# A change to a kernel

A Trainium2 kernel in raw Bass. Each change is traced through the code before it is run; then its result is given, and at the end why.

## The inputs

From the reference program:

~~~python
D_MODEL = 1024
BATCH = 1
SEQ = 128
DEPTH = 2
DEC_BATCH = 1
DEC_SEQ = 256
PAST_LEN = 128
GRID_W = 64
N_A_LAYERS = (DEPTH + 1) // 2
N_C_LAYERS = DEPTH // 2
MIX_W = D_MODEL
A_W = MIX_W // 2
HD_A = 64
H_A = A_W // HD_A
W_LORA = 64
A_LORA = 64
G_LORA = 128
A_COLS = 3 * A_W + 2 * W_LORA + 2 * A_LORA + G_LORA
B_W = MIX_W - A_W
H_B = 4
GD_B = B_W // H_B
CHUNK = 128
AB_COLS = A_COLS + 2 * B_W
CONV_W = 31
CONV_HALF = CONV_W // 2
N_KEYS = 128
N_EXPERTS = N_KEYS * N_KEYS
PEER_HEADS = 8
PEER_TOPK = 16
D_QUERY = 256
D_HALF = D_QUERY // 2
PEER_BLOCK = 128
EPS = 1e-6
LN_EPS = 1e-5
GN_EPS = 64e-5
kernel_name = 'hybrid_rwkv7_gmlp_conformer_peer_dit_step'
~~~

The reference program's inputs, by name, type and shape:

~~~text
x_prompt: float32 [1, 128, 1024]
x_sample: float32 [1, 256, 1024]
state_rwkv: float32 [1, 1, 2, 8, 64, 64]
c: float32 [1, 1024]
c_ctx: float32 [1024]
w_mod: float32 [2, 1024, 6144]
b_mod: float32 [2, 6144]
norm1: float32 [2, 1024]
norm2: float32 [2, 1024]
norm_f: float32 [1024]
w_in_ab: float32 [1, 1024, 2944]
mu_a: float32 [1, 1920]
w0: float32 [1, 2, 512]
w2: float32 [1, 2, 64, 512]
a0: float32 [1, 2, 512]
a2: float32 [1, 2, 64, 512]
g2: float32 [1, 128, 512]
k_k: float32 [1, 512]
k_a: float32 [1, 512]
r_k: float32 [1, 512]
lnx_g: float32 [1, 512]
lnx_b: float32 [1, 512]
lnv_g: float32 [1, 512]
lnv_b: float32 [1, 512]
w_s: float32 [1, 4, 128, 128]
b_s: float32 [1, 4, 128]
w_out_ab: float32 [1, 1024, 1024]
w_pw1: float32 [1, 1024, 2048]
b_pw1: float32 [1, 2048]
conv_k: float32 [1, 31, 1024]
conv_b: float32 [1, 1024]
lnc_g: float32 [1, 1024]
lnc_b: float32 [1, 1024]
w_pw2: float32 [1, 1024, 1024]
b_pw2: float32 [1, 1024]
w_query: float32 [2, 1024, 2048]
sub_keys: float32 [2, 2, 128, 128]
expert_u: float32 [2, 16384, 1024]
expert_v: float32 [2, 16384, 1024]
~~~

## The kernel

This version passes the check below. Parts that the changes do not touch are left out, as marked.

~~~python
from contextlib import ExitStack
import numpy as np
import concourse.bass as bass
from concourse import mybir
P = 128
D = 1024
DC = D // P
T_CTX, T_LAT = 128, 256
T = T_CTX + T_LAT
GROUPS = ((0, T_CTX), (T_CTX, T))
A_W = 512
HEAD = 64
# ... lines 13 to 17 left out
TS = T + 1
# ... lines 19 to 25 left out
TAP_STEP, TAP_ROUND = 4, 4
# ... lines 27 to 41 left out
F16 = mybir.dt.float16
# ... lines 43 to 48 stand in the diff
    ("ident", 128), ("mean_d", 128), ("iota", 128), ("zeros", 128), ("b_mod", 96), ("norm1", 16), ("norm2", 16),
    ("norm_f", 8), ("b_pw1", 16), ("conv_k", 8 * CONV_W), ("conv_b", 8), ("lnc_g", 8), ("lnc_b", 8), ("b_pw2", 8),
    ("sk", 2 * 2 * P), ("cvec", 16), ("sel", 4),
# ... lines 52 to 58 stand in the diff
]
def offsets(entries):
    at, out = 0, {}
# ... lines 62 to 65 left out
SM, NSMALL = offsets(SMALL)
MX, NMIXER = offsets(MIXER)
# ... lines 68 to 91 left out
class Steps:
    def __init__(self, eng, sem):
        self.eng, self.sem, self.n = eng, sem, 0
    def mark(self, ins):
        self.n += 1
        ins.then_inc(self.sem, 1)
    def settle(self):
        self.eng.wait_ge(self.sem, self.n)
    def link(self, ins):
        self.mark(ins)
        self.settle()
# ... lines 103 to 146 left out
def build_trunk(nc, x_t, small_d, mixer_d, w_tiles, e_u, e_v, y_t, s_new):
    ctx = ExitStack()
    with ctx:
        def sb(name, cols, dt=F32):
            return ctx.enter_context(nc.sbuf_tensor(name, [P, cols], dt))
        def sem(name):
            return ctx.enter_context(nc.semaphore(name))
        x_sb = sb("x_sb", DC * T)
        x3 = x_sb[:, :].rearrange("p (c t) -> p c t", t=T)
# ... lines 156 to 158 left out
        scale = sb("scale", 2 * 2 * 16)
        epsb = sb("epsb", 4)
        iota_h = sb("iota_h", P, F16)
        IN_AT = 20032
        MROW = D
        ARENA = 44096 - NMIXER - DC * T - 4
        with ExitStack() as mixers:
            h_sb = mixers.enter_context(nc.sbuf_tensor("h_sb", [P, DC * T + 4], F32))
            smallm = mixers.enter_context(nc.sbuf_tensor("smallm", [P, NMIXER], F32))
            arena = mixers.enter_context(nc.sbuf_tensor("arena", [P, ARENA], F32))
        with ExitStack() as parts:
            parts.enter_context(nc.sbuf_tensor("before_parts", [P, DC * T + 4 + NMIXER + IN_AT], F32))
            in_split = parts.enter_context(nc.sbuf_tensor("in_split", [P, IN_SPLIT * 2 * D], F32R))
            in_h = parts.enter_context(nc.sbuf_tensor("in_h", [P, 2 * DC * T], F32R))
        assert IN_AT + IN_SPLIT * 2 * D + 2 * DC * T <= ARENA - MROW
        in_hp = in_h[:, :].rearrange("p (x c t) -> p x c t", x=2, t=T)
        h3 = h_sb[:, 0:DC * T].rearrange("p (c t) -> p c t", t=T)
        split = sb("split", SPLIT * 2 * D, F32R)
# ... lines 177 to 184 left out
        hot_g = sb("hot_g", GRP * 2 * JQ, F16)
        gate_sum = sb("gate_sum", GRP // 2 * JQ)
        QW = JQ * T
        gated = sb("gated", 2 * QW)
        bank = [ctx.enter_context(nc.psum_tensor("bank%d" % i, [P, 512], F32)) for i in range(8)]
        def sm(name, a=0, b=None):
            buf, at = (small, SM) if name in SM else (smallm, MX)
            o, n = at[name]
            return buf[:, o + a:o + (n if b is None else b)]
# ... lines 194 to 197 left out
        scale5 = scale[:, :].rearrange("p (l n c g) -> p l n c g", l=2, n=2, g=2)
# ... lines 199 to 221 left out
        pool_init = sem("pool_init")
# ... lines 223 to 226 left out
        mod_added = sem("mod_bias_added")
# ... lines 228 to 233 stand in the diff
        zs_ready = sem("z_shifted")
        act_ready = sem("act_inputs_ready")
# ... lines 236 to 241 stand in the diff
        ex_ready = sem("exps_ready")
# ... lines 243 to 246 left out
        lt_ready = sem("lt_ready")
# ... lines 248 to 253 stand in the diff
        gm_ev = sem("gmlp_mixed_evac")
        mix_ready = sem("mixer_input_ready")
        bonus_read = sem("bonus_read")
        conv_act = sem("conv_activated")
# ... lines 258 to 263 stand in the diff
        prod_ready = sem("conv_products_ready")
# ... lines 265 to 284 left out
        sq3 = ar(0, 3072).rearrange("p (c t) -> p c t", t=T)
        root = ar(3072, T)
        rstd = ar(3072 + T, T)
# ... lines 288 to 291 left out
        GM = ZP + A_CH * (TS + 2)
        gu = ar(GM, 4 * T).rearrange("p (c t) -> p c t", t=T)
        gv = ar(GM + 1536, 4 * T).rearrange("p (c t) -> p c t", t=T)
        gc = ar(GM + 3072, 4 * T).rearrange("p (c t) -> p c t", t=T)
        gs = ar(GM + 4608, 4 * T).rearrange("p (c t) -> p c t", t=T)
# ... lines 297 to 314 left out
        tmp1, tmp2, tmp3 = (c4(ar(lt_o + i * 1540, 1540)) for i in range(3))
        ysum = c4(take(1540))
        nkk = c4(take(1540))
# ... lines 318 to 327 left out
        CO = DC * NROW * ROWP
        acc = ar(CO, DC * T).rearrange("p (c t) -> p c t", t=T)
        acq = ar(CO + 3072, DC * T).rearrange("p (c t) -> p c t", t=T)
        accs = ar(CO + 6144, DC * T).rearrange("p (c t) -> p c t", t=T)
        lroot = ar(CO + 9216 + T, T)
        lrstd = ar(CO + 9216 + 2 * T, T)
# ... lines 334 to 361 left out
        both = take(4096)
# ... lines 363 to 382 left out
        def mod_bank(k):
# ... lines 384 to 389 stand in the diff
            return a[:, m, :].rearrange("p (r t) -> p r t", t=ROW)
        block = ctx.enter_context(nc.Block())
        @block.sync
        def _(sp):
            def put(n, src, free, count):
# ... lines 395 to 397 left out
                sp.dma_start(ring[:, sl * D:(sl + 1) * D], src).then_inc(w_land[sl], 16)
# ... lines 399 to 426 left out
            for c in (0, 4):
                sp.dma_start(x3[:, c:c + 4], xd[:, c:c + 4]).then_inc(s_x, 16)
# ... lines 429 to 436 left out
            for d in range(2):
                sp.dma_start(s_new[d].rearrange("q p i -> p q i"), sm("s0", d * 256, (d + 1) * 256)
                             .rearrange("p (q i) -> p q i", i=HEAD)).then_inc(s_out, 16)
# ... lines 440 to 448 left out
        def _(pool):
# ... lines 450 to 458 stand in the diff
                    r, p_ = (n0 + k) % RING, (e0 + k) % SPLIT
                    pool.wait_ge(hi_ready, val(i, 4, e0 + k + 1))
                    pool.tensor_tensor(split[:, (2 * p_ + 1) * D:(2 * p_ + 2) * D], ring[:, r * D:(r + 1) * D],
                                       split[:, 2 * p_ * D:(2 * p_ + 1) * D].bitcast(F32), ALU.subtract)\
# ... lines 463 to 473 left out
            for m in range(IN_CH):
                if m == 1:
                    for c in range(DC):
                        pool.wait_ge(in_h_hi, c + 1)
                        pool.tensor_tensor(in_hp[:, 1, c], h3[:, c], in_hp[:, 0, c].bitcast(F32), ALU.subtract)\
                            .then_inc(in_h_lo, 1)
                r, o = (POS["in"] + m) % RING * D, m % IN_SPLIT * 2 * D
                pool.wait_ge(in_hi, m + 1)
                pool.tensor_tensor(in_split[:, o + D:o + 2 * D], ring[:, r:r + D], in_split[:, o:o + D].bitcast(F32),
# ... lines 483 to 485 left out
            pool.memset(zc[:, :, :, :], 0.0).then_inc(pool_init, 1)
            for m in range(DC):
# ... lines 488 to 496 left out
                pool.tensor_tensor(acq[:, m, :], pr[:, 0], pr[:, 2], ALU.add).then_inc(pool_tap, 1)
            rests(1)
        @block.scalar
        def _(act):
            st = Steps(act, a_step)
            norm_n = [0]
# ... lines 503 to 508 left out
            def round_tile(l, e, it=None):
# ... lines 510 to 514 left out
                act.activation(split[:, 2 * p_ * D:(2 * p_ + 1) * D], ring[:, r * D:(r + 1) * D], ACT.Copy)\
                   .then_inc(hi_ready, 1)
            def in_round(m):
                n = POS["in"] + m
                act.wait_ge(w_land[n % RING], 16 * (n // RING + 1))
                o = m % IN_SPLIT * 2 * D
                act.activation(in_split[:, o:o + D], ring[:, n % RING * D:(n % RING + 1) * D], ACT.Copy)\
                   .then_inc(in_hi, 1)
            def norm_act(l, which, ready=None, count=None):
                u = norm_n[0]
                norm_n[0] += 1
                sq3, h3, root = norm_bufs(which)[:3]
                for c in range(DC):
                    if ready is not None:
# ... lines 529 to 535 stand in the diff
                if which < 2:
                    act.wait_ge(mod_ready, 2 * l + which + 1)
                    if (l, which) == (0, 0):
                        for m in range(IN_SPLIT):
                            in_round(m)
                    if which == 1 and l == 0:
                        act.wait_ge(s_out, 32)
                    if which == 1:
                        for e in range(EARLY):
                            round_tile(l, e)
                    for c in range(DC):
                        act.wait_ge(xn_ready, DC * u + c + 1)
                        a, b = GROUPS[1]
                        act.activation(h3[:, c, a:b], sq3[:, c, a:b], ACT.Identity,
                                       scale=scale5[:, l, which, c, 1:2],
                                       bias=mod4[:, l, 24 * which + c, 1:2]).then_inc(h_ready, 1)
                        if (l, which) == (0, 0):
                            act.wait_ge(h_ready, c + 1)
                            act.activation(in_hp[:, 0, c], h3[:, c], ACT.Copy).then_inc(in_h_hi, 1)
                        if which == 1:
                            act.wait_ge(h_ready, DC * (2 * l + 1) + c + 1)
                            act.activation(hp4[:, 0, c], ph[:, c], ACT.Copy).then_inc(hi_h, 1)
# ... lines 558 to 564 stand in the diff
                act.wait_ge(dense_used, dense(POS["in"] + m))
# ... lines 566 to 568 left out
                if m < A_CH:
                    st.mark(act.activation(zp[:, m, 1:1 + T_CTX], ps[:, 0:T_CTX], ACT.Copy))
                    act.activation(zp[:, m, 1 + LAT0:1 + TS], ps[:, T_CTX:T], ACT.Copy).then_inc(z_evac, 1)
                else:
                    dst = gu[:, m - 15, :] if m < 19 else gv[:, m - 19, :]
                    act.activation(dst, ps[:, 0:T], ACT.Copy).then_inc(z_evac, 1)
# ... lines 575 to 583 stand in the diff
            mod_evac(2)
# ... lines 585 to 587 left out
            act.activation(sg, zs[:, 14, :], ACT.Sigmoid).then_inc(act_ready, 1)
# ... lines 589 to 602 stand in the diff
                                   bias=sm("w0", 4 * d + p, 4 * d + p + 1)).then_inc(lw_ev, 1)
                    act.wait_ge(lw_mm, 8 * d + 2 * p + 2)
                    act.activation(tmp2[:, p, :], half_bank(p)[:, 0:TS], ACT.Sigmoid,
# ... lines 606 to 615 stand in the diff
                    if j in MOD_EVAC and dd == d:
# ... lines 617 to 642 left out
            act.wait_ge(st_in, 5)
            act.activation(gq, gy, ACT.Square).then_inc(act_ready, 1)
            for p in range(4):
                act.wait_ge(st_mm, 12 + p + 1)
                act.activation(gmean[:, p, :], bank[4 + p][:, 0:TS], ACT.Sqrt, bias=epsb[:, 2:3]).then_inc(st_rt, 1)
# ... lines 648 to 722 left out
            for m in range(8):
                act.wait_ge(dense_used, dense(POS["pw1"] + 2 * m + 1))
                act.activation(glug[:, m % 2, :], bank[2 * (m % 2) + 1][:, 0:T], ACT.Sigmoid,
                               bias=sm("b_pw1", 8 + m, 9 + m)).then_inc(glu_g, 1)
# ... lines 727 to 733 left out
                with act.Fori(0, POOL_TAPS // TAP_STEP) as it:
                    for t in range(TAP_STEP):
                        w = DVE_TAPS + t
                        act.activation(prod[:, m % 2, bass.ds(it * TAP_STEP + t, 1), :].rearrange(
                                           "p o (r t) -> p (o r) t", t=ROW),
                                       zc[:, m, :, bass.ds(it * TAP_STEP + w, ROW)], ACT.Copy,
                                       scale=small[:, bass.ds(it * (DC * TAP_STEP) + (SM["conv_k"][0] + DC * w + m),
                                                              1)]).then_inc(prod_ready, 1)
            mod_evac(10)
            for c in range(DC):
# ... lines 744 to 750 stand in the diff
                               bias=sm("lnc_b", c, c + 1)).then_inc(conv_act, 1)
            mod_evac(11)
            for m in range(8):
# ... lines 754 to 756 left out
                act.activation(pw2t[:, m % 2, :], bank[m % 4][:, 0:T], ACT.Identity,
                               bias=sm("b_pw2", m, m + 1)).then_inc(pw2_ev, 1)
# ... lines 759 to 762 left out
        def _(pe):
            norm_n = [0]
            def landed(n):
                pe.wait_ge(w_land[n % RING], 16 * (n // RING + 1))
            def wt(n, c):
                o = (n % RING) * D + c * P
                return ring[:, o:o + P]
            def norm_pe(which=0):
                sq3 = norm_bufs(which)[0]
                u = norm_n[0]
# ... lines 773 to 780 stand in the diff
                    if ready is not None:
# ... lines 782 to 784 left out
            hs = [h3[:, c, :] for c in range(DC)]
# ... lines 786 to 788 left out
            def mod_step(k, q):
                if q == 0:
# ... lines 791 to 794 left out
                    pe.matmul(mod_bank(k)[:, :], nil[:, 0:P], nil.unsqueeze(1).to_broadcast([P, 2, 2 * P]),
# ... lines 796 to 798 left out
                for c in (2 * q, 2 * q + 1):
                    n = POS["mod%d" % k] + c
                    for hf in range(2):
                        o = (n % RING) * D + hf * 512
                        g = 32 * (hf + 2 * (c % 2))
                        mm = pe.matmul(mod_bank(k)[g:g + 2, :], sil3[:, c, :], ring[:, o:o + 512],
                                       start=False, stop=True, skip_group_check=True)
# ... lines 806 to 818 left out
                mm.then_inc(row_mm, 1)
# ... lines 820 to 825 stand in the diff
                if m >= 4:
                    pe.wait_ge(z_evac, m - 3)
                pe.wait_ge(in_lo, m + 1)
                for c in range(DC):
                    if m == 0:
                        pe.wait_ge(in_h_lo, c + 1)
                    for x, y in PARTS:
                        o = (m % IN_SPLIT * 2 + x) * D + c * P
# ... lines 834 to 838 left out
            for g in range(4):
# ... lines 840 to 852 stand in the diff
                if g < 3:
# ... lines 854 to 860 stand in the diff
                    mm = pe.matmul(half_bank(g)[:, b * P:(b + 1) * P], gtok[:, g * T + b * P:g * T + (b + 1) * P],
                                   sm("w_sT", g * P, (g + 1) * P), start=False, stop=True, skip_group_check=True)
# ... lines 863 to 868 left out
                mod_step(3, q)
# ... lines 870 to 888 stand in the diff
                        if d == 0:
# ... lines 890 to 892 left out
                    pe.matmul(half_bank(p)[:, 0:TS], sm("a2", p * P, (p + 1) * P)[q], zs[q, 13, :], start=True,
# ... lines 894 to 905 left out
                eye = sm("eye64")
                for j, (dd, name, g, e) in enumerate(RW_JOBS):
# ... lines 908 to 922 left out
                    if name in ("X", "U", "S", "Y"):
                        s = g
                        for ci, (chain, c) in enumerate(SCAN[d][s]):
                            which = 0 if chain == "lat" else 1
                            g3, w0 = c // 2, (c % 2) * 4
# ... lines 928 to 1003 left out
            for p in range(4):
                pe.matmul(bank[p][:, 0:TS], sm("head_mean"), ysum[:, p, :], start=True, stop=True).then_inc(st_mm, 1)
            pe.wait_ge(act_ready, 8)
            for p in range(4):
                pe.matmul(bank[4 + p][:, 0:TS], sm("head_mean"), gq[:, p, :], start=True, stop=True)\
                  .then_inc(st_mm, 1)
# ... lines 1010 to 1016 stand in the diff
            pe.wait_ge(bonus_read, 4)
# ... lines 1018 to 1028 left out
                mm.then_inc(dense_used, 1)
            ys = [ya3[:, c * T:(c + 1) * T] for c in range(4)] + [yb[:, c, :] for c in range(4)]
# ... lines 1031 to 1036 stand in the diff
                def part(e, x, a, b):
                    o = (2 * ((E0 + e) % SPLIT) + x) * D
# ... lines 1039 to 1078 left out
                for first, uq, vq, gq_ in PHASES:
# ... lines 1080 to 1109 left out
                    def values(e, sl):
                        for b in range(3):
                            for hf in range(2):
                                for x, y in PARTS:
                                    mm = pe.matmul(bank[2 * b + hf][:, :], cp4[:, sl, x, b * P:(b + 1) * P],
                                                   part(e, y, hf * 512, (hf + 1) * 512), start=False, stop=True,
                                                   skip_group_check=True)
# ... lines 1117 to 1141 left out
                for c in range(DC):
# ... lines 1143 to 1146 left out
                                          sm("ident"))
# ... lines 1148 to 1153 stand in the diff
            pe.wait_ge(out_used, 16)
# ... lines 1155 to 1165 left out
                mm = mean(c)
# ... lines 1167 to 1174 stand in the diff
            mod_turn(11)
            for m in range(8):
                if m >= 4:
# ... lines 1178 to 1186 stand in the diff
            norm_n = [0]
            dve.sem_inc(mult_done, 2)
            dve.wait_ge(s_small, 16)
# ... lines 1190 to 1202 stand in the diff
                                                 ALU.mult, ALU.mult).then_inc(y_ready, 1)
                    return
                dve.wait_ge(mod_ready, 2 * l + which + 1)
                a, b = GROUPS[0]
                first = st.n
                for c in range(DC + 1):
                    if c < DC:
                        st.mark(dve.tensor_tensor(sq3[:, c, :], x3[:, c, :], rstd, ALU.mult))
                    if c >= 1:
                        dve.wait_ge(v_step, first + c)
                        dve.tensor_scalar(h3[:, c - 1, a:b], sq3[:, c - 1, a:b], scale5[:, l, which, c - 1, 0:1],
                                          mod4[:, l, 24 * which + c - 1, 0:1], ALU.mult, ALU.add)\
                           .then_inc(xn_ready, 1)
            def mod_add(k):
                dve.wait_ge(row_mm, k + 1)
                o = MOD_COL
                dve.tensor_tensor(modv[:, 16 * k:16 * k + 16].rearrange("p (c g) -> p c g", g=2),
                                  bank[7][:, o:o + 16].rearrange("p (c g) -> p c g", g=2),
                                  sm("b_mod", 8 * k, 8 * k + 8).unsqueeze(2).to_broadcast([P, 8, 2]), ALU.add)\
# ... lines 1222 to 1224 left out
                if k % 3 == 1:
                    dve.scalar_tensor_tensor(
# ... lines 1227 to 1232 stand in the diff
            dve.wait_ge(pool_init, 3)
            dve.wait_ge(s_mixer, 32)
            for m in range(A_CH):
                dve.wait_ge(z_evac, m + 1)
                t = zshift[:, m % 2, :]
                z = zp[:, m, 1:1 + TS]
                st.link(dve.tensor_tensor(t, zp[:, m, 0:TS], zp[:, m, 2:2 + TS], ALU.add))
                st.link(dve.scalar_tensor_tensor(t, t, 0.5, z, ALU.mult, ALU.subtract))
                dve.scalar_tensor_tensor(zs[:, m, :], t, sm("mu", m, m + 1), z, ALU.mult, ALU.add)\
                   .then_inc(zs_ready, 1)
# ... lines 1243 to 1252 stand in the diff
                if g == 2:
                    mod_add(2)
                dve.wait_ge(gm_mm, g + 1)
                dve.tensor_tensor(yb[:, g, :], gu[:, g, :], half_bank(g)[:, 0:T], ALU.mult).then_inc(gm_ev, 1)
            dve.wait_ge(zs_ready, A_CH)
            for p in range(4):
# ... lines 1259 to 1268 stand in the diff
                step = 1 if d == 0 else -1
                for p in range(4):
# ... lines 1271 to 1277 stand in the diff
                st.mark(dve.scalar_tensor_tensor(bt_, nkk, -1.0, tmp2, ALU.mult, ALU.mult))
                st.settle()
                for p in range(4):
                    st.mark(dve.tensor_scalar(tmp2[:, p, :], tmp2[:, p, :], -1.0, sm("k_a", p, p + 1),
                                              ALU.add, ALU.mult))
                st.settle()
                st.link(dve.scalar_tensor_tensor(tmp2, tmp2, 1.0, zs[:, 4:8, :], ALU.add, ALU.mult))
                if d == 0:
                    st.link(dve.tensor_copy(kdsum, tmp2))
                else:
                    st.link(dve.tensor_tensor(kdsum, kdsum, tmp2, ALU.add))
                st4 = state.rearrange("p (w s x) -> p w s x", w=2, s=2)
                st.mark(dve.tensor_copy(st4[:, 0, 0, :], sm("s0", d * 256, d * 256 + 256)))
                st.mark(dve.memset(st4[:, 1, 0, :], 0.0))
# ... lines 1292 to 1294 left out
                st.mark(dve.tensor_copy(pC3[:, 0:2, :], rt_[:, :, off:T_CTX:CHUNK].rearrange("p q c -> p c q")))
                st.mark(dve.tensor_copy(pC3[:, 2:6, :], rt_[:, :, LAT0 + off:TS:CHUNK].rearrange("p q c -> p c q")))
                st.mark(dve.tensor_tensor(bt_, bt_, kt_, ALU.mult))
                st.settle()
                dve.tensor_tensor(rt_, rt_, zs[:, 0:4, :], ALU.mult)
                dve.tensor_tensor(kt_, kt_, tmp2, ALU.mult)
                dve.tensor_tensor(at_, at_, nkk, ALU.mult).then_inc(sc_ready, 1)
# ... lines 1302 to 1308 left out
                for j, (dd, name, g, e) in enumerate(RW_JOBS):
# ... lines 1310 to 1339 left out
                    elif name == "S":
                        s = g
                        n = len(SCAN[d][s])
                        for ci, (chain, c) in enumerate(SCAN[d][s]):
                            which = 0 if chain == "lat" else 1
# ... lines 1345 to 1350 left out
                            ins = dve.tensor_tensor(
# ... lines 1352 to 1356 left out
                    else:
                        s = g
                        n = len(SCAN[d][s])
                        for ci, (chain, c) in enumerate(SCAN[d][s]):
# ... lines 1361 to 1365 left out
                            else:
                                ins = dve.tensor_tensor(y, y, yp, ALU.add)
                            if ci < n - 1:
                                st.mark(ins)
# ... lines 1370 to 1374 left out
            st.link(dve.tensor_tensor(tmp0, kdsum, zs[:, 0:4, :], ALU.mult))
# ... lines 1376 to 1378 left out
            for p in range(4):
                dve.wait_ge(st_mm, 8 + p + 1)
                ins = dve.tensor_tensor(gy[:, p, :], ysum[:, p, :], bank[p][:, 0:TS], ALU.subtract)
            ins.then_inc(st_in, 1)
            dve.wait_ge(st_in, 5)
            for p in range(4):
# ... lines 1385 to 1391 stand in the diff
                                          ALU.mult, ALU.add))
                st.link(dve.tensor_tensor(gy[:, p, :], gy[:, p, :], rt_[:, p, :], ALU.add))
                dve.wait_ge(kk_ss, 8 + p + 1)
                for t0, c0, n in SEG:
                    ins = dve.tensor_tensor(ya3[:, p * T + t0:p * T + t0 + n], gy[:, p, c0:c0 + n],
                                            bank[4 + p][:, c0:c0 + n], ALU.mult)
                    if t0 == 0:
                        st.mark(ins)
                ins.then_inc(mix_ready, 1)
            def residual(l, gate, c, src, done):
                for g, (a, b) in enumerate(GROUPS):
                    ins = dve.scalar_tensor_tensor(x3[:, c, a:b], src[:, a:b], mod4[:, l, gate + c, g:g + 1],
                                                   x3[:, c, a:b], ALU.mult, ALU.add)
# ... lines 1405 to 1412 left out
            def top16(rows, vals, idxs, tmps, free=None):
                for r, v in zip(rows, vals):
                    st.mark(dve.max(v[:, 0:8], r))
# ... lines 1416 to 1577 left out
                    residual(l, 40, c, bank[6 + c % 2], out_used)
# ... lines 1579 to 1585 stand in the diff
                dve.scalar_tensor_tensor(out, zc[:, m, :, bass.ds(val(i, TAP_ROUND, t), ROW)],
                                         small[:, bass.ds(val(i, DC * TAP_ROUND, SM["conv_k"][0] + DC * t + m), 1)],
                                         out, ALU.mult, ALU.add).then_inc(conv_tap, 1)
            def conv_join(m):
                dve.wait_ge(pool_tap, 4 * (m + 1))
                dve.wait_ge(conv_tap, DVE_TAPS * (m + 1))
                st.link(dve.tensor_tensor(acc[:, m, :], acc[:, m, :], accs[:, m, :], ALU.add))
                dve.tensor_tensor(acc[:, m, :], acc[:, m, :], acq[:, m, :], ALU.add).then_inc(conv_done, 1)
            for m in range(DC):
# ... lines 1595 to 1604 left out
                dve.tensor_scalar(row(accs, m), zc[:, m, :, 1:1 + ROW], sm("conv_k", DC + m, DC + m + 1), None,
# ... lines 1606 to 1612 left out
            dve.wait_ge(st_mm, 17)
# ... lines 1614 to 1623 stand in the diff
                dve.wait_ge(pw2_ev, m + 1)
# ... lines 1625 to 1630 left out
def _constants():
    c = {}
    c["ident"] = np.eye(P)
    c["mean_d"] = np.full((P, P), 1.0 / D)
    c["mean_p"] = np.full((P, P), 1.0 / P)
    blk = (np.arange(P)[:, None] // HEAD == np.arange(P)[None, :] // HEAD) * 1.0
    c["head_sum"] = blk
    c["head_mean"] = blk / HEAD
    c["iota"] = np.tile(np.arange(P), (P, 1))
    s = (np.arange(P) % CHUNK)[:, None]
    t = np.arange(CHUNK)[None, :]
    c["strict"] = np.concatenate([s < t, s > t], 1)
    c["incl"] = np.concatenate([s <= t, s >= t], 1)
# ... lines 1644 to 1648 left out
    c["bands"] = np.concatenate(bands, 1)
    c["eye64"] = (s == t)
    keep = np.ones((2, TS))
    for ch in range(NCH):
        keep[0, tcol(ch)] = 0
        keep[1, tcol(ch) + CHUNK - 1] = 0
# ... lines 1655 to 1661 stand in the diff
    return v.reshape(-1, P).T
def _tiles(w):
    n = w.shape[1] // P
    return w.reshape(DC, P, n, P).transpose(2, 1, 0, 3).reshape(n, P, D)
def kernel(**inputs):
    import concourse.bacc as _bacc
    from concourse.bass_utils import run_bass_kernel_spmd as _run
    a = {k: np.asarray(v) for k, v in inputs.items()}
    sm = _constants()
    cc = np.concatenate
# ... lines 1672 to 1674 left out
    sm["norm_f"] = _cols(a["norm_f"])
    sm["mu"] = _cols(a["mu_a"][0])
    sm["w0"] = cc([_cols(a["w0"][0, d]) for d in range(2)], 1)
    sm["a0"] = cc([_cols(a["a0"][0, d]) for d in range(2)], 1)
    for k in ("k_k", "k_a", "r_k", "lnx_g", "lnx_b", "lnv_g", "lnv_b", "b_pw1", "conv_b", "lnc_g", "lnc_b", "b_pw2"):
        sm[k] = _cols(a[k][0])
# ... lines 1681 to 1715 left out
~~~

## The check

Each version is built for the chip and then run in the instruction-level simulator with its race detector on. The run must end, and the outputs must be finite and agree with the reference within bounds. A version can fail by a data race, a semaphore race, a deadlock, NaN or inf, wrong values, a read of memory that it has not written, or a refusal by the build. The simulator fills memory that was never written with NaN and refuses most reads of bytes that still belong to an earlier tile.

## Change 1, to the kernel above

~~~diff
--- before.py
+++ after.py
@@ -43,6 +43,7 @@
 GATE_UP = 2.0 ** 14
 U32 = mybir.dt.uint32
 EPS, LN_EPS, GN_EPS = 1e-6, 1e-5, 64e-5
+TQ = T // 4
 DECAY = float(np.exp(-0.5))
 LOWEST = -3.4e38
 SMALL = [
@@ -52,7 +53,7 @@
 ]
 MIXER = [
     ("mean_p", 128), ("head_sum", 128), ("head_mean", 128), ("strict", 128), ("incl", 128), ("bands", 12 * 64),
-    ("eye64", 64), ("keep", 2 * TS), ("ones", 128), ("mu", 15), ("w0", 8), ("a0", 8), ("k_k", 4), ("k_a", 4),
+    ("eye64", 64), ("keep", 2 * TS), ("pick", 128), ("mu", 15), ("w0", 8), ("a0", 8), ("k_k", 4), ("k_a", 4),
     ("r_k", 4), ("lnx_g", 4), ("lnx_b", 4), ("lnv_g", 4), ("lnv_b", 4), ("w2", A_W), ("a2", A_W), ("g2", A_W),
     ("w_sT", 4 * P), ("b_s", 4 * P),
     ("s0", 2 * NP_ * HEAD),
@@ -228,6 +229,8 @@
         sq_ready = sem("squares_ready")
         ss_ready = sem("mean_square_ready")
         rt_ready = sem("root_ready")
+        rs_ready = sem("inverse_root_ready")
+        rs_spread = sem("inverse_root_spread")
         xn_ready = sem("x_normed")
         h_ready = sem("h_ready")
         z_evac = sem("z_evacuated")
@@ -236,6 +239,9 @@
         kk_sq = sem("kk_squares")
         kk_ss = sem("kk_sums")
         kk_rt = sem("kk_roots")
+        kk_ready = sem("kk_inverse_norms_ready")
+        kk_spread = sem("kk_inverse_norms_spread")
+        kk_used = sem("kk_scaled")
         lw_mm = sem("lora_products")
         lw_ev = sem("lora_evacuated")
         lw_sum = sem("log_decay_summed")
@@ -248,6 +254,8 @@
         st_in = sem("stat_inputs")
         st_mm = sem("stat_products")
         st_rt = sem("stat_roots")
+        gm_ready = sem("gmlp_inverse_roots_ready")
+        gm_spread = sem("gmlp_inverse_roots_spread")
         gm_t = sem("gmlp_transposed")
         gm_te = sem("gmlp_transposed_evac")
         gm_mm = sem("gmlp_mixed")
@@ -258,6 +266,8 @@
         gm_norm = sem("gmlp_normed")
         out_used = sem("expert_out_added")
         res_done = sem("residual_added")
+        ln_ready = sem("conv_inverse_root_ready")
+        ln_spread = sem("conv_inverse_root_spread")
         glu_g = sem("glu_gate_ready")
         glu_done = sem("glu_done")
         conv_tap = sem("conv_taps_added")
@@ -384,6 +394,8 @@
             return bank[2 + k if k < 2 else 7 if k < 10 else 6]
         def half_bank(p):
             return bank[4 + p if p < 3 else 0]
+        def spread_bank(g):
+            return bank[4 + g if g < 3 else 3]
         def norm_bufs(which):
             return ((sq3, h3, root, rstd), (psq, ph, proot, prstd), (fsq, ph, proot, prstd))[which]
         def row(a, m):
@@ -450,9 +462,10 @@
             pool.memset(zp[:, :, 0:1], 0.0).then_inc(pool_init, 1)
             pool.memset(zp[:, :, T_CTX + 1:T_CTX + 2], 0.0).then_inc(pool_init, 1)
             pool.memset(zp[:, :, TS + 1:TS + 2], 0.0).then_inc(pool_init, 1)
-            pool.memset(epsb[:, 0:1], EPS).then_inc(pool_init, 1)
-            pool.memset(epsb[:, 1:2], LN_EPS).then_inc(pool_init, 1)
+            pool.memset(epsb[:, 0:1], EPS * (32.0 / D) ** 2).then_inc(pool_init, 1)
+            pool.memset(epsb[:, 1:2], LN_EPS / 16).then_inc(pool_init, 1)
             pool.memset(epsb[:, 2:3], GN_EPS).then_inc(pool_init, 1)
+            pool.memset(epsb[:, 3:4], LN_EPS * (32.0 / D) ** 2).then_inc(pool_init, 1)
             def rests(l):
                 n0, e0 = POS["peer%d" % l], SEQ_TILES * l
                 def rest(k, i=0):
@@ -529,7 +542,8 @@
                         act.wait_ge(ready, count(c))
                     act.activation(sq3[:, c, :], x3[:, c, :], ACT.Square).then_inc(sq_ready, 1)
                 act.wait_ge(ss_ready, u + 1)
-                act.activation(root, bank[0][:, 0:T], ACT.Sqrt, bias=epsb[:, 0:1]).then_inc(rt_ready, 1)
+                act.activation(root[:, 0:TQ], bank[0][:, 0:TQ], ACT.Sqrt, bias=epsb[:, 0:1], scale=(32.0 / D) ** 2)\
+                   .then_inc(rt_ready, 1)
                 if (l, which) == (0, 0):
                     mod_evac(0)
                     mod_evac(1)
@@ -558,7 +572,7 @@
             act.sem_inc(gelu_done, 2)
             act.wait_ge(s_small, 16)
             act.activation(silc, silc, ACT.Silu).then_inc(silc_ready, 1)
-            act.wait_ge(pool_init, 6)
+            act.wait_ge(pool_init, 7)
             act.wait_ge(s_x, 32)
             norm_act(0, 0)
             for m in range(IN_CH):
@@ -575,9 +589,8 @@
             for g in range(4):
                 act.wait_ge(st_in, g + 1)
                 act.activation(gs[:, g, :], gc[:, g, :], ACT.Square).then_inc(act_ready, 1)
-            for g in range(4):
-                act.wait_ge(st_mm, 4 + g + 1)
-                act.activation(gs[:, g, :], half_bank(g)[:, 0:T], ACT.Sqrt, bias=epsb[:, 1:2]).then_inc(st_rt, 1)
+            act.wait_ge(st_mm, 8)
+            act.activation(gs[:, 0, :], bank[4][:, 0:T], ACT.Sqrt, bias=epsb[:, 1:2], scale=1.0 / 16).then_inc(st_rt, 1)
             for g in range(4):
                 act.wait_ge(gm_t, g + 1)
                 act.activation(gtok[:, g * T:(g + 1) * T], bank[g][:, 0:T], ACT.Copy).then_inc(gm_te, 1)
@@ -589,14 +602,13 @@
             act.wait_ge(kk_sq, 1)
             act.activation(tmp2, nkk, ACT.Square).then_inc(act_ready, 1)
             mod_evac(3)
-            for p in range(4):
-                act.wait_ge(kk_ss, p + 1)
-                act.activation(tmp1[:, p, :], bank[p][:, 0:TS], ACT.Sqrt).then_inc(kk_rt, 1)
+            act.wait_ge(kk_ss, 4)
+            act.activation(tmp1[:, 0, :], bank[4][:, 0:TS], ACT.Sqrt).then_inc(kk_rt, 1)
             for d in range(2):
                 if d == 1:
                     act.wait_ge(rw_mm, RW_AT[(0, "Y", 3)] + 1)
                 else:
-                    act.wait_ge(lw_sum, 1)
+                    act.wait_ge(kk_spread, 4)
                 for p in range(4):
                     act.wait_ge(lw_mm, 8 * d + 2 * p + 1)
                     act.activation(tmp1[:, p, :], bank[p][:, 0:TS], ACT.Sigmoid,
@@ -606,10 +618,10 @@
                                    bias=sm("a0", 4 * d + p, 4 * d + p + 1)).then_inc(lw_ev, 1)
                 if d == 0:
                     mod_evac(4)
-                act.wait_ge(lw_sum, 2 * d + 2)
+                act.wait_ge(lw_sum, 2 * d + 1)
                 act.activation(rt_, tmp3, ACT.Exp, scale=-DECAY).then_inc(ex_ready, 1)
                 act.activation(kt_, tmp3, ACT.Exp, scale=DECAY).then_inc(ex_ready, 1)
-                act.wait_ge(lw_sum, 2 * d + 3)
+                act.wait_ge(lw_sum, 2 * d + 2)
                 act.activation(at_, tmp1, ACT.Exp, scale=-DECAY).then_inc(ex_ready, 1)
                 mod_evac((5, 8)[d])
                 for j, (dd, name, g, e) in enumerate(RW_JOBS):
@@ -744,7 +756,8 @@
                 act.wait_ge(st_in, 6 + c)
                 act.activation(acq[:, c, :], accs[:, c, :], ACT.Square).then_inc(act_ready, 1)
             act.wait_ge(st_mm, 18)
-            act.activation(lroot, bank[5][:, 0:T], ACT.Sqrt, bias=epsb[:, 1:2]).then_inc(st_rt, 1)
+            act.activation(lroot[:, 0:TQ], bank[5][:, 0:TQ], ACT.Sqrt, bias=epsb[:, 3:4], scale=(32.0 / D) ** 2)\
+               .then_inc(st_rt, 1)
             for c in range(DC):
                 act.wait_ge(st_in, 14 + c)
                 act.activation(h3[:, c, :], accs[:, c, :], ACT.Silu, scale=sm("lnc_g", c, c + 1),
@@ -773,8 +786,19 @@
                 norm_n[0] += 1
                 for c in range(DC):
                     pe.wait_ge(sq_ready, DC * u + c + 1)
-                    mm = pe.matmul(bank[0][:, 0:T], sm("mean_d"), sq3[:, c, :], start=(c == 0), stop=(c == DC - 1))
+                    for g in range(4):
+                        mm = pe.matmul(bank[0][32 * g:32 * g + 32, 0:TQ], sm("mean_d", 0, 32),
+                                       sq3[:, c, TQ * g:TQ * g + TQ], start=(c == 0), stop=(c == DC - 1),
+                                       skip_group_check=True)
                 mm.then_inc(ss_ready, 1)
+            def norm_spread(which=0):
+                rstd = norm_bufs(which)[3]
+                u = norm_n[0]
+                pe.wait_ge(rs_ready, u)
+                for g in range(4):
+                    mm = pe.matmul(bank[5][:, TQ * g:TQ * g + TQ], sm("mean_d")[32 * g:32 * g + 32],
+                                   rstd[32 * g:32 * g + 32, 0:TQ], start=True, stop=True)
+                mm.then_inc(rs_spread, 1)
             def linear(n, out, rhs, ready=None, before=0):
                 landed(n)
                 for c in range(DC):
@@ -820,6 +844,7 @@
             norm_pe()
             mod_rows(0)
             mod_rows(1)
+            norm_spread()
             mod_turn(0)
             mod_turn(1)
             for m in range(IN_CH):
@@ -840,13 +865,16 @@
                 pe.matmul(bank[g][:, 0:T], sm("mean_p"), gv[:, g, :], start=True, stop=True).then_inc(st_mm, 1)
             for g in range(4):
                 pe.wait_ge(act_ready, g + 1)
-                pe.matmul(half_bank(g)[:, 0:T], sm("mean_p"), gs[:, g, :], start=True, stop=True).then_inc(st_mm, 1)
+                pe.matmul(bank[4][32 * g:32 * g + 32, 0:T], sm("mean_p", 0, 32), gs[:, g, :], start=True, stop=True,
+                          skip_group_check=True).then_inc(st_mm, 1)
             pe.wait_ge(st_in, 4)
             mod_step(2, 0)
+            pe.wait_ge(gm_ready, 1)
+            for g in range(4):
+                pe.matmul(spread_bank(g)[:, 0:T], sm("mean_p")[32 * g:32 * g + 32], gs[32 * g:32 * g + 32, 0, :],
+                          start=True, stop=True).then_inc(gm_spread, 1)
             for g in range(4):
                 pe.wait_ge(gm_norm, g + 1)
-                if g == 0:
-                    pe.wait_ge(st_rt, 4)
                 for b in range(3):
                     mm = pe.transpose(bank[g][:, b * P:(b + 1) * P], gc[:, g, b * P:(b + 1) * P], sm("ident"))
                 mm.then_inc(gm_t, 1)
@@ -854,7 +882,7 @@
                     mod_step(2, g + 1)
             for g in range(4):
                 pe.wait_ge(gm_te, g + 1)
-                pe.matmul(half_bank(g)[:, 0:T].rearrange("p (b t) -> p b t", t=P), sm("ones")[0:1],
+                pe.matmul(half_bank(g)[:, 0:T].rearrange("p (b t) -> p b t", t=P), sm("keep", 1, 2)[0:1].to_broadcast([1, P]),
                           sm("b_s", g * P, (g + 1) * P)[0:1].unsqueeze(1).to_broadcast([1, 3, P]), start=True,
                           stop=False, skip_group_check=True)
                 for b in range(3):
@@ -870,19 +898,24 @@
             pe.wait_ge(act_ready, 7)
             pe.wait_ge(gm_ev, 4)
             for p in range(4):
-                pe.matmul(bank[p][:, 0:TS], sm("head_sum"), tmp2[:, p, :], start=True, stop=True).then_inc(kk_ss, 1)
+                pe.matmul(bank[4][32 * p:32 * p + 32, 0:TS], sm("head_sum", 48, 80), tmp2[:, p, :], start=True,
+                          stop=True, skip_group_check=True).then_inc(kk_ss, 1)
             mod_turn(3)
+            pe.wait_ge(kk_ready, 1)
+            for p in range(4):
+                pe.matmul(bank[p][:, 0:TS], sm("pick")[32 * p:32 * p + 32], tmp1[32 * p:32 * p + 32, 0, :], start=True,
+                          stop=True).then_inc(kk_spread, 1)
             def H(hp):
                 return slice(hp * 64, hp * 64 + 64)
             for d in range(2):
                 q = slice(d * 64, d * 64 + 64)
-                if d == 0:
-                    pe.wait_ge(kk_rt, 4)
-                else:
+                if d == 1:
                     pe.wait_ge(rw_evA, RW_EV[RW_AT[(0, "U", 3)]][1])
                     pe.wait_ge(rw_evV, RW_EV[RW_AT[(0, "Y", 3)]][1])
                     mod_turn(7)
                 for p in range(4):
+                    if d == 0:
+                        pe.wait_ge(kk_used, p + 1)
                     pe.matmul(bank[p][:, 0:TS], sm("w2", p * P, (p + 1) * P)[q], th[q], start=True, stop=True)\
                       .then_inc(lw_mm, 1)
                     if p == 3:
@@ -1010,7 +1043,7 @@
             pe.wait_ge(sc_ready, 3)
             for p in range(4):
                 pe.matmul(bank[p][:, 0:TS], sm("head_sum"), tmp0[:, p, :], start=True, stop=True).then_inc(kk_ss, 1)
-            pe.wait_ge(st_rt, 8)
+            pe.wait_ge(st_rt, 5)
             for p in range(4):
                 pe.matmul(bank[4 + p][:, 0:TS], sm("g2", p * P, (p + 1) * P), sg, start=True, stop=True)\
                   .then_inc(kk_ss, 1)
@@ -1031,6 +1064,7 @@
             for m in range(RING, 8):
                 linear(POS["out"] + m, bank[m][:, 0:T], ys)
             norm_pe(1)
+            norm_spread(1)
             pe.wait_ge(res_done, 8)
             def peer_pe(l):
                 E0, U0, V0, M0 = SEQ_TILES * l, NK * l, NK * l, NK * l
@@ -1148,6 +1182,7 @@
                     mm.then_inc(out_t, 1)
             peer_pe(0)
             norm_pe()
+            norm_spread()
             def mean(c):
                 pe.wait_ge(conv_done, c + 1)
                 return pe.matmul(bank[4][:, 0:T], sm("mean_d"), acc[:, c, :], start=(c == 0), stop=(c == DC - 1))
@@ -1167,8 +1202,16 @@
             mm.then_inc(st_mm, 1)
             for c in range(DC):
                 pe.wait_ge(act_ready, 9 + c)
-                mm = pe.matmul(bank[5][:, 0:T], sm("mean_d"), acq[:, c, :], start=(c == 0), stop=(c == DC - 1))
+                for g in range(4):
+                    mm = pe.matmul(bank[5][32 * g:32 * g + 32, 0:TQ], sm("mean_d", 0, 32),
+                                   acq[:, c, TQ * g:TQ * g + TQ], start=(c == 0), stop=(c == DC - 1),
+                                   skip_group_check=True)
             mm.then_inc(st_mm, 1)
+            pe.wait_ge(ln_ready, 1)
+            for g in range(4):
+                mm = pe.matmul(bank[5][:, TQ * g:TQ * g + TQ], sm("mean_d")[32 * g:32 * g + 32],
+                               lrstd[32 * g:32 * g + 32, 0:TQ], start=True, stop=True)
+            mm.then_inc(ln_spread, 1)
             mod_turn(10)
             mod_rows(11)
             pe.wait_ge(conv_act, 8)
@@ -1178,9 +1221,11 @@
                     pe.wait_ge(pw2_ev, m - 3)
                 linear(POS["pw2"] + m, bank[m % 4][:, 0:T], hs)
             norm_pe(1)
+            norm_spread(1)
             pe.wait_ge(res_done, 16)
             peer_pe(1)
             norm_pe(2)
+            norm_spread(2)
         @block.vector
         def _(dve):
             st = Steps(dve, v_step)
@@ -1190,13 +1235,18 @@
             st.mark(dve.tensor_copy(iota_h[:, :], sm("iota")))
             def bc(ap, shape):
                 return ap.to_broadcast(shape)
+            def norm_inverse(which):
+                root, rstd = norm_bufs(which)[2:]
+                norm_n[0] += 1
+                dve.wait_ge(rt_ready, norm_n[0])
+                dve.reciprocal(rstd[:, 0:TQ], root[:, 0:TQ]).then_inc(rs_ready, 1)
             def norm_dve(l, which):
-                sq3, h3, root, rstd = norm_bufs(which)
+                sq3, h3 = norm_bufs(which)[:2]
                 final = which == 2
-                u = norm_n[0]
-                norm_n[0] += 1
-                dve.wait_ge(rt_ready, u + 1)
-                st.link(dve.reciprocal(rstd, root))
+                if (l, which) != (0, 0):
+                    norm_inverse(which)
+                rstd = bank[5][:, 0:T]
+                dve.wait_ge(rs_spread, norm_n[0])
                 if final:
                     for c in range(DC):
                         dve.scalar_tensor_tensor(h3[:, c, :], x3[:, c, :], sm("norm_f", c, c + 1), rstd,
@@ -1227,6 +1277,7 @@
                         scale5[:, l, n], mod4[:, l, 24 * n + 8:24 * n + 16], 1.0,
                         sm("norm%d" % (n + 1), 8 * l, 8 * l + 8).unsqueeze(2).to_broadcast([P, 8, 2]),
                         ALU.add, ALU.mult).then_inc(mod_ready, 1)
+            norm_inverse(0)
             mod_add(0)
             mod_add(1)
             norm_dve(0, 0)
@@ -1243,10 +1294,11 @@
             for g in range(4):
                 dve.wait_ge(st_mm, g + 1)
                 dve.tensor_tensor(gc[:, g, :], gv[:, g, :], bank[g][:, 0:T], ALU.subtract).then_inc(st_in, 1)
+            dve.wait_ge(st_rt, 1)
+            dve.reciprocal(gs[:, 0, :], gs[:, 0, :]).then_inc(gm_ready, 1)
             for g in range(4):
-                dve.wait_ge(st_rt, g + 1)
-                st.link(dve.reciprocal(gs[:, g, :], gs[:, g, :]))
-                st.link(dve.tensor_tensor(gc[:, g, :], gc[:, g, :], gs[:, g, :], ALU.mult))
+                dve.wait_ge(gm_spread, g + 1)
+                st.link(dve.tensor_tensor(gc[:, g, :], gc[:, g, :], spread_bank(g)[:, 0:T], ALU.mult))
                 dve.tensor_scalar(gc[:, g, :], gc[:, g, :], sm("lnv_g", g, g + 1), sm("lnv_b", g, g + 1),
                                   ALU.mult, ALU.add).then_inc(gm_norm, 1)
             for g in range(4):
@@ -1259,10 +1311,13 @@
                 ins = dve.tensor_scalar(nkk[:, p, :], zs[:, 4 + p, :], sm("k_k", p, p + 1), None, ALU.mult)
             ins.then_inc(kk_sq, 1)
             mod_add(3)
-            dve.wait_ge(kk_rt, 4)
-            st.link(dve.tensor_scalar(tmp1, tmp1, 1e-12, None, ALU.max))
-            st.link(dve.reciprocal(tmp1, tmp1))
-            dve.scalar_tensor_tensor(nkk, nkk, -1.0, tmp1, ALU.mult, ALU.mult).then_inc(lw_sum, 1)
+            dve.wait_ge(kk_rt, 1)
+            st.link(dve.tensor_scalar(tmp1[:, 0, :], tmp1[:, 0, :], 1e-12, None, ALU.max))
+            dve.reciprocal(tmp1[:, 0, :], tmp1[:, 0, :]).then_inc(kk_ready, 1)
+            for p in range(4):
+                dve.wait_ge(kk_spread, p + 1)
+                dve.scalar_tensor_tensor(nkk[:, p, :], nkk[:, p, :], -1.0, bank[p][:, 0:TS], ALU.mult, ALU.mult)\
+                   .then_inc(kk_used, 1)
             dve.memset(ysum[:, :, T_CTX:LAT0], 0.0)
             for d in range(2):
                 dve.wait_ge(lw_ev, 8 * d + 8)
@@ -1271,7 +1326,7 @@
                     ins = dve.tensor_tensor_scan(tmp3[:, p, ::step], sm("keep", d * TS, (d + 1) * TS)[:, ::step],
                                                  tmp1[:, p, ::step], 0.0, ALU.mult, ALU.add)
                 ins.then_inc(lw_sum, 1)
-                dve.wait_ge(lw_sum, 2 * d + 2)
+                dve.wait_ge(lw_sum, 2 * d + 1)
                 dve.tensor_tensor(tmp1, tmp3, tmp1, ALU.subtract).then_inc(lw_sum, 1)
                 if d == 0:
                     mod_add(4)
@@ -1385,7 +1440,7 @@
                 dve.wait_ge(kk_ss, 4 + p + 1)
                 dve.tensor_tensor(rt_[:, p, :], zs[:, 8 + p, :], bank[p][:, 0:TS], ALU.mult).then_inc(bonus_read, 1)
             for p in range(4):
-                dve.wait_ge(st_rt, 4 + p + 1)
+                dve.wait_ge(st_rt, p + 2)
                 st.link(dve.reciprocal(gmean[:, p, :], gmean[:, p, :]))
                 st.link(dve.tensor_tensor(gy[:, p, :], gy[:, p, :], gmean[:, p, :], ALU.mult))
                 st.link(dve.tensor_scalar(gy[:, p, :], gy[:, p, :], sm("lnx_g", p, p + 1), sm("lnx_b", p, p + 1),
@@ -1579,7 +1634,7 @@
             peer_dve(0)
             dve.wait_ge(out_used, 16)
             norm_dve(1, 0)
-            dve.wait_ge(pool_init, 7)
+            dve.wait_ge(pool_init, 8)
             def conv(m, i, t):
                 out = row((acc, accs)[t % 2], m)
                 dve.wait_ge(conv_tap, val(i, TAP_ROUND, m * DVE_TAPS + t - 1))
@@ -1614,10 +1669,11 @@
             for c in range(DC):
                 dve.tensor_tensor(accs[:, c, :], acc[:, c, :], bank[4][:, 0:T], ALU.subtract).then_inc(st_in, 1)
             dve.wait_ge(st_in, 13)
-            dve.wait_ge(st_rt, 9)
-            st.link(dve.reciprocal(lrstd, lroot))
+            dve.wait_ge(st_rt, 6)
+            dve.reciprocal(lrstd[:, 0:TQ], lroot[:, 0:TQ]).then_inc(ln_ready, 1)
+            dve.wait_ge(ln_spread, 1)
             for c in range(DC):
-                dve.tensor_tensor(accs[:, c, :], accs[:, c, :], lrstd, ALU.mult).then_inc(st_in, 1)
+                dve.tensor_tensor(accs[:, c, :], accs[:, c, :], bank[5][:, 0:T], ALU.mult).then_inc(st_in, 1)
             mod_add(10)
             mod_add(11)
             for m in range(8):
@@ -1655,7 +1711,8 @@
     keep[:, T_CTX] = 0
     c["keep"] = np.tile(keep.reshape(1, -1), (P, 1))
     c["zeros"] = np.zeros((P, P))
-    c["ones"] = np.ones((P, P))
+    r = np.arange(P)
+    c["pick"] = (r[:, None] // 16 % 2 == r[None, :] // HEAD) / 16.0
     c["sel"] = (np.arange(P)[:, None] % 64 == np.array([0, 1, 32, 33])[None, :])
     return {k: np.asarray(v, np.float32) for k, v in c.items()}
 def _cols(v):
~~~

### Trace

1. The hunks, in order.
- `TQ = T // 4` = 96.
- MIXER: `ones` becomes `pick`, both 128 columns.
- Nine semaphores are added: rs_ready, rs_spread, kk_ready, kk_spread, kk_used, gm_ready, gm_spread, ln_ready, ln_spread.
- `spread_bank` gives banks 4, 5, 6, 3.
- Pool: epsb columns 0 and 1 are rescaled, column 3 is new, and pool_init gains one.
- ACT: norm root on 96 columns; one gMLP root; one kk root; lw_sum thresholds drop by one; conv root on 96 columns.
- PE: packed sums in 32-partition blocks, then spread matmuls for norm, gMLP, kk and conv; the bias matmul uses `keep`; st_rt 8 becomes 5.
- DVE: `norm_inverse`, bank 5 read as rstd, spread banks read for gMLP and kk, new st_rt, lw_sum and pool_init counts, conv reads bank 5.
- Host: `pick` replaces `ones`.

2. Norm arithmetic. For g = 0, `mean_d[:, 0:32]` puts the mean square of columns 0..95 on partitions 0..31; g = 3 puts 288..383 on 96..127. ACT forms sqrt((ms + EPS)/1024) = sqrt(ms + EPS)/32, as epsb column 0 is EPS*(1/32)^2. The reciprocal is 32/sqrt. The spread sums 32 rows times 1/1024, a factor of 1/32, giving 1/sqrt at `bank[5][:, 96g:96g+96]`. Conv is the same with epsb column 3. The values hold.

3. gMLP arithmetic. Root = sqrt(var + LN_EPS)/4, reciprocal 4/sqrt, spread 32/128 = 1/4. The product is 1/sqrt.

4. kk arithmetic. `head_sum` columns 48..63 belong to head 0 and 64..79 to head 1, so block p carries head 0 on its first 16 rows and head 1 on the last 16. `pick` row r has 1/16 where r//16%2 equals column//64: sixteen rows sum to 1. A zero column would become 1e12, finite, then be multiplied by nkk.

5. Do the packed writes damage each other's written-bits? Each `start=True` output covers one quadrant. The Trainium skill (PSUM) says first_mm clears the bank only on quadrants written. In the norm loop, g = 0..3 at c = 0 start their own quadrants, and c = 1..7 accumulate. Closed.

6. Norm order at (0,0). PE runs norm_pe, mod_rows(0), mod_rows(1), then waits rs_ready 1. ACT gives rt_ready 1 before mod_evac(0). DVE calls `norm_inverse(0)` before mod_add(0), so rs_ready needs no row_mm. No cycle. PE's norm_n is already 1 in norm_spread; DVE's is 1 at `wait_ge(rs_spread, norm_n[0])`. Later norms count 2, 3, 4, 5 alike.

7. Bank 5 as rstd: who holds it before? In norm(0,1) it held the out product of m = 5; norm_pe(1) waits for every sq_ready, and those squares follow residuals that read it. Who overwrites it while DVE reads? After the first norm the bank choice for the input product is left out; `z_evac, m - 3` shows a distance of four, and mod banks are 2, 3, 7. For pw1 the gate lies in banks 1 and 3. In the peer part the early bank choices are left out.

8. The four spread matmuls of norm_spread use rows 32g:32g+32, so four row tiles write all quadrants of bank 5 at disjoint columns. Can they collide? The Trainium skill (PSUM) says two TensorE writes from different row tiles of one tiling mode into one bank × quadrant raise a collision on silicon at four or more columns; here there are 96. No wait stands between them, and conv does the same. This remains an actual hazard on the chip. The check is the simulator with its race detector; the printed lines do not show whether it models overlap inside one TensorE queue. The skill also says matmuls start and complete in program order. The gMLP and kk spreads use four different banks and avoid the case.

9. gMLP waits. st_mm reaches 8 only after all gs reads, so ACT may write gs[:, 0]. DVE waits st_rt 1, reciprocates in place, gm_ready 1. PE then overwrites bank 4, whose sqrt read is finished. Bank 3 held the mean of g = 3; PE has waited st_in 4. DVE rewrites gc[g] after gm_spread; PE had waited act_ready 4, so ACT's square reads are done, and st_in 4 covers DVE's own earlier writes. The removed `st_rt, 4` guarded bank 0 (half_bank(3)), no longer used for variance. The transpose into bank 3 waits gm_norm 4, after DVE's read. Closed.

10. kk waits. The sums enter bank 4 after gm_ev 4. ACT waits kk_ss 4 and writes tmp1[:, 0]. DVE waits kk_rt 1, links the max, reciprocates, kk_ready. PE spreads into banks 0..3. At d = 0, ACT waits kk_spread 4 before rewriting tmp1, so PE's reads are over. PE waits kk_used p+1 before overwriting bank p: 1 for bank 0, 4 for bank 3. Is nkk settled before DVE's `bt_`? lw_ev 8 requires the p = 3 product, which requires kk_used 4. Closed.

11. Counts.
- lw_sum: d = 0 gives 1 and 2, d = 1 gives 3 and 4; ACT and DVE wait 1, 2, 3, 4.
- st_rt: 1, then 2..5, then 6; waits are 1, p+2, 5, 6.
- pool_init: three zp and four epsb make 7, zc makes 8; both waits match. kk_ss still ends at 12.

12. Conv: ACT's root read of bank 5 precedes ln_ready, so the spread's overwrite is ordered. DVE waits ln_spread 1, and st_in 13 covers accs. Banks 6 and 7 of the mod work are separate.

13. Operands. No changed DVE instruction has more than one PSUM tensor input: `x3` with bank 5, `nkk` with bank p, `gc` with the spread bank, `accs` with bank 5. Stationary starts 0, 32, 64, 96 are legal tile rows. `sm("keep", 1, 2)[0:1]` is keep[0, 1]; only chunk starts and column 128 are zeroed in row 0, so it is 1. MIXER keeps its width, and `pick` is filled by the host before DMA. `epsb` has four columns. A renamed `ones` read in left-out lines is not shown.

14. Weighing. Scales, counts and hand-overs agree. The riskiest new access is the set of four row tiles into bank 5; program-order completion and disjoint columns close it for values, while overlap within TensorE stays an unproved possibility. The forecast is a pass, with a bank conflict as the main alternative.

Verdict before the run: it passes the check (chance of passing: 74 in 100).

### Result

The version failed with a data race.

~~~text
PsumBankConflict: PSUM bank conflict (core 0): PE WRITE(bank5) and the earlier PE WRITE(bank5) both use PSUM bank 5, partitions 0-31, and nothing orders them: the earlier instruction is PE instruction #67 and engine PE is only synchronized with PE instructions through #58. PSUM collision: two Tensor Engine matmuls from different row tiles (stationary operands at SBUF partitions 0 and 32, tiling mode 32x128) write the same PSUM bank quadrant (partitions 0-127 and 0-127) without ordering. The PE array runs different row tiles of one tiling mode concurrently; on trn2 this is NRT error 1004 (PSUM_COLLISION) at 4 or more fp32 columns per matmul and silently wrong sums at 1-2 columns.
Prior Instruction I-4563 :  PE Matmult wait:S[inverse_root_ready]>=1 out=[dt.float32@bank5_set:[[512, 128], [1, 96]]] in=[dt.float32@arena_set+3456:[[35519, 32], [1, 96]], dt.float32@small_set+128:[[1476, 32], [1, 128]]] start_tensor_calc=True stop_tensor_calc=True tile_size=(32, 128) tile_position=(0, 0) 
Current Instruction I-4564 :  PE Matmult out=[dt.float32@bank5_set+96:[[512, 128], [1, 96]]] in=[dt.float32@arena_set+1140064:[[35519, 32], [1, 96]], dt.float32@small_set+47360:[[1476, 32], [1, 128]]] start_tensor_calc=True stop_tensor_calc=True tile_size=(32, 128) tile_position=(32, 0) 
~~~

## Trying a fix

Step 8 found this. I-4563 and I-4564 are the g = 0 and g = 1 matmuls of `norm_spread`, row tiles 0 and 32, both into bank 5. Each needs a completion wait before its successor; the conv spread repeats the slip. DVE must then count four.

~~~diff
--- before.py
+++ after.py
@@ -797,7 +797,8 @@
                 pe.wait_ge(rs_ready, u)
                 for g in range(4):
-                    mm = pe.matmul(bank[5][:, TQ * g:TQ * g + TQ], sm("mean_d")[32 * g:32 * g + 32],
-                                   rstd[32 * g:32 * g + 32, 0:TQ], start=True, stop=True)
-                mm.then_inc(rs_spread, 1)
+                    if g > 0:
+                        pe.wait_ge(rs_spread, 4 * (u - 1) + g)
+                    pe.matmul(bank[5][:, TQ * g:TQ * g + TQ], sm("mean_d")[32 * g:32 * g + 32],
+                              rstd[32 * g:32 * g + 32, 0:TQ], start=True, stop=True).then_inc(rs_spread, 1)
             def linear(n, out, rhs, ready=None, before=0):
                 landed(n)
@@ -1210,7 +1211,8 @@
             pe.wait_ge(ln_ready, 1)
             for g in range(4):
-                mm = pe.matmul(bank[5][:, TQ * g:TQ * g + TQ], sm("mean_d")[32 * g:32 * g + 32],
-                               lrstd[32 * g:32 * g + 32, 0:TQ], start=True, stop=True)
-            mm.then_inc(ln_spread, 1)
+                if g > 0:
+                    pe.wait_ge(ln_spread, g)
+                pe.matmul(bank[5][:, TQ * g:TQ * g + TQ], sm("mean_d")[32 * g:32 * g + 32],
+                          lrstd[32 * g:32 * g + 32, 0:TQ], start=True, stop=True).then_inc(ln_spread, 1)
             mod_turn(10)
             mod_rows(11)
@@ -1247,5 +1249,5 @@
                     norm_inverse(which)
                 rstd = bank[5][:, 0:T]
-                dve.wait_ge(rs_spread, norm_n[0])
+                dve.wait_ge(rs_spread, 4 * norm_n[0])
                 if final:
                     for c in range(DC):
@@ -1672,5 +1674,5 @@
             dve.wait_ge(st_rt, 6)
             dve.reciprocal(lrstd[:, 0:TQ], lroot[:, 0:TQ]).then_inc(ln_ready, 1)
-            dve.wait_ge(ln_spread, 1)
+            dve.wait_ge(ln_spread, 4)
             for c in range(DC):
                 dve.tensor_tensor(accs[:, c, :], accs[:, c, :], bank[5][:, 0:T], ALU.mult).then_inc(st_in, 1)
~~~

Every spread matmul into bank 5 now starts only after the previous row tile has completed. `rs_spread` gains four per norm, so PE waits 4(u-1)+g and DVE waits 4u; `ln_spread` ends at 4. The gMLP and kk spreads use distinct banks, and their later writers follow reads by DVE. No cycle arises, as each wait counts only earlier PE work. The main risk is a hidden fault in bank 5 use at left-out lines. Chance of passing: 82 in 100.

The patched version passed the check.

The run confirms that the `rs_spread` and `ln_spread` waits with the new DVE counts pass the check; the patched version was not run on a chip. The patch cures the fault: four row tiles enter bank 5 one after another. It gives up their overlap and keeps every packed root and spread. Only the norm site was named by a message, so the conv hunk is not proven alone. The printed lines show no further place to mend.

## Why change 1 failed

The rule goes by bank × quadrant, whatever the columns: the message and the Trainium skill (PSUM) both forbid unordered writes there from different row tiles of one tiling mode. Before the change, the norm and conv sums used the full `sm("mean_d")` and all partitions of their inputs, so each had one row tile. The fault is real on a chip: the skill measured error 1004 at four or more fp32 columns.

The trace in hindsight. Step 8 found the exact pair and rule, asking of the row tiles "Can they collide?" and noting "No wait stands between them". The finding was then set aside because "the printed lines do not show whether it models overlap inside one TensorE queue", and the argument leaned on program-order completion. That order does not exclude overlap: the Trainium skill (TensorE) describes row tiles running concurrently, and its PSUM page says such writes need software ordering. Step 14 repeats the error with "program-order completion and disjoint columns close it for values"; the collision rule ignores columns, and its outcome is an error or wrong sums. A certain breach of a stated chip rule, under a check that lists data races, should have decided the forecast.

Step 5 is right for column tiles and should have been contrasted with step 8. Step 11 lumps the `lw_sum` waits together: the printed DVE wait is at `2 * d + 1`, so 1 and 3, while ACT waits 1, 2, 3 and 4. The counts still agree. Step 7's list of mod banks leaves out bank 6, which `mod_bank` gives for k of 10 and 11; bank 5 is not touched by it.

To carry over. When a matmul is split by 32-partition slices of its stationary operand, check that unordered row tiles write different PSUM banks or quadrants. Disjoint columns and one issuing queue do not separate them.
